# A change to a kernel

A Trainium2 kernel in raw Bass. Each change is traced through the code before it is run; then its result is given, and at the end why.

## The inputs

From the reference program:

~~~python
D_MODEL = 1024
BATCH = 1
SEQ = 512
DEPTH = 2
N_Q_HEADS = 8
N_KV_HEADS = 2
HEAD_DIM = 64
Q_GROUP = N_Q_HEADS // N_KV_HEADS
WINDOW = 128
BLOCK = 128
ROPE_THETA = 500000.0
ROT_DIM = HEAD_DIM // 4
ATTN_WIDTH = N_Q_HEADS * HEAD_DIM
KV_WIDTH = N_KV_HEADS * HEAD_DIM
NEG_INF = -1e30
CONV_WIDTH = D_MODEL // 2
CONV_K = 3
SSM_WIDTH = D_MODEL // 2
SSM_GROUP = 16
SSM_GROUPS = SSM_WIDTH // SSM_GROUP
SSM_STATE = 64
DT_MIN = 1e-3
DT_MAX = 1e-1
N_BRANCH = 3
GATE_WIDTH = N_BRANCH * D_MODEL
FFN_HIDDEN = -(-8 * D_MODEL // (3 * 256)) * 256
NORM_EPS = 1e-6
IN_SIZES = (ATTN_WIDTH, KV_WIDTH, KV_WIDTH, CONV_WIDTH, CONV_WIDTH, CONV_WIDTH, SSM_WIDTH, GATE_WIDTH)
IN_COLS = sum(IN_SIZES)
IN_SPLITS = tuple(int(v) for v in np.cumsum(IN_SIZES)[:-1])
DEPTH_2 = 1
V_DIM = 2 * HEAD_DIM
N_HEADS = D_MODEL // V_DIM
D_QK = 2 * N_HEADS * HEAD_DIM
D_V = N_HEADS * V_DIM
D_CONV = D_MODEL
CONV_WIDTH_2 = 31
D_FF = 4 * D_MODEL
N_BRANCH_2 = 2
N_MOD = 6
Q_BLOCK = 128
def setup_inputs(seed=0):
    out = dict(first_inputs(seed))
    for name, value in second_inputs(seed + 1).items():
        if name != "x":
            out[name + "_2"] = value
    return out
def setup_inputs(seed=0):
    import zlib
    import numpy as np
    out = dict(_drawn_inputs(seed))
    spreads = {}
    factors = {'ssm_a_re': 200.0,
     'lambda_q2_2': 8.0,
     'lambda_k2_2': 8.0,
     'b_gate': 4.754,
     'attn_sinks': 3.469,
     'ssm_a_im': 40.224,
     'ssm_b_re': 55.024,
     'ssm_b_im': 55.296,
     'ssm_c_re': 56.288,
     'ssm_c_im': 55.144,
     'ssm_log_dt': 44.096}
    for name, (base, spread) in spreads.items():
        noise = np.random.default_rng([zlib.crc32(name.encode()), seed]).standard_normal(out[name].shape)
        drawn = base * np.exp(spread * noise) if base else spread * noise
        out[name] = __import__('jax').numpy.asarray(drawn.astype(out[name].dtype))
    for name, factor in factors.items():
        out[name] = (out[name] * factor).astype(out[name].dtype)
    return out
~~~

## The kernel

This version passes the check below. Parts that the changes do not touch are left out, as marked.

~~~python
import concourse.bass as bass
from concourse import mybir
from contextlib import ExitStack, contextmanager
import math
F32 = mybir.dt.float32
F32R = mybir.dt.float32r
ALU = mybir.AluOpType
ACT = mybir.ActivationFunctionType
AX = mybir.AxisListType
P = 128
T = 512
NB = T // P
D = 1024
KD = D // P
DEPTH = 2
EPS = 1e-6
# ... lines 17 to 29 left out
HEADS2, VD = 8, 128
# ... lines 31 to 35 left out
IN_U, IN_K, IN_V, IN_Q, IN_CB, IN_CC, IN_CX, IN_G = 2304, 512, 640, 0, 768, 1280, 1792, 2816
# ... lines 37 to 63 left out
class Count:
    def __init__(self, eng, sem, reached=0):
        self.eng, self.sem, self.base, self.k = eng, sem, 0, reached
    def done(self, ins):
        ins.then_inc(self.sem, 1)
        self.k += 1
        self.eng.wait_ge(self.sem, self.base + self.k)
# ... lines 71 to 81 left out
def build(nc, d):
    with ExitStack() as top:
# ... lines 84 to 87 left out
        def sem(name):
            s = top.enter_context(nc.semaphore(name))
            all_sems.append(s)
            return s
# ... lines 92 to 95 left out
        ident = sb(top, "ident", [P, P])
        band = sb(top, "band", [P, 2 * P])
        ones = sb(top, "ones", [P, 2])
        neg_half = sb(top, "neg_half", [P, 32])
        rstd = sb(top, "rstd", [P, 32])
# ... lines 101 to 109 left out
        ps = top.enter_context(nc.psum_tensor("ps", [P, 8, T], F32))
# ... lines 111 to 134 left out
        dve_step = sem("dve_step")
        act_step = sem("act_step")
        squares = sem("squares")
        square_sum = sem("square_sum")
        sums_done = sem("sums_done")
        mean_done = sem("mean_done")
        rstd_done = sem("rstd_done")
        spread = sem("spread")
# ... lines 143 to 151 left out
        before = [0]
        def place(u, turn0):
            return (before[0] + u) % SLOTS, turn0 + (before[0] + u) // SLOTS
        def load_unit(sp, u, src, turn0=0):
# ... lines 156 to 196 left out
        def multiplied(eng, u, turn0=0):
            s, turn = place(u, turn0)
            eng.wait_ge(used[s], turn + 1)
# ... lines 200 to 202 left out
        def dve_add_squares(dve, steps, sq, before=0, turn=0):
# ... lines 204 to 208 left out
        def pe_sum(pe, sq, bank, sem_in=None, value=0, n_sq=1):
            if sem_in is not None:
                pe.wait_ge(sem_in, value)
            for n in range(NB):
                for kt in range(n_sq):
                    ins = pe.matmul(ps[:, bank, n:n + 1], sq[:, kt, n * P:(n + 1) * P], ones[:, 0:1],
                                    start=kt == 0, stop=kt == n_sq - 1)
            ins.then_inc(sums_done, 1)
        def dve_mean(dve, bank, turn, c_mean, width=NB, div=D):
            dve.wait_ge(sums_done, turn + 1)
            c_mean.done(dve.tensor_scalar(rstd[:, 0:width], ps[:, bank, 0:width], 1.0 / div, EPS, ALU.mult, ALU.add))
        def pool_rsqrt(pool, turn, width=NB):
            pool.wait_ge(mean_done, turn + 1)
            pool.tensor_tensor(rstd[:, 0:width], rstd[:, 0:width], neg_half[:, 0:width], ALU.pow).then_inc(rstd_done, 1)
        def pe_spread(pe, src, bank, sem_in, turn):
            pe.wait_ge(sem_in, turn + 1)
            for n in range(NB):
                ins = pe.matmul(ps[:, bank, n * P:(n + 1) * P], src[:, n:n + 1].to_broadcast([P, P]), ident[:, :],
                                start=True, stop=True)
            ins.then_inc(spread, 1)
# ... lines 229 to 235 left out
        def dve_rest(dve, steps, tiles, gain, h_hi, h_lo, sq, total=0):
# ... lines 237 to 252 left out
        def act_next(act, tiles, gain, hi, sq, ready):
            for kt in tiles:
                ready(kt)
                act.activation(hi[:, kt, :], x[:, kt, :], ACT.Identity, scale=gain[:, kt:kt + 1], bias=0.0).then_inc(next_hi, 1)
                act.activation(sq[kt], x[:, kt, :], ACT.Square).then_inc(next_square, 1)
# ... lines 258 to 265 left out
        def act_keep_row(act, row):
            act.wait_ge(spread, 1)
            act.activation(row, ps[:, SPREAD_BANK, :], ACT.Copy).then_inc(row_kept, 1)
        def act_normed(act, tiles, src, h_hi):
            for kt in tiles:
                act.wait_ge(normed, kt + 1)
                act.activation(h_hi[:, kt, :], src[:, kt, :], ACT.Copy).then_inc(h_hi_done, 1)
# ... lines 273 to 281 left out
        SUM_BANK, SPREAD_BANK = 7, 6
        LAST_MIX_BANK, LAST_DOWN_BANK, SPARE_BANK = 4, 4, 4
        def pe_norm(pe, sq, turn=0):
# ... lines 285 to 353 left out
        prod_lo = sem("prod_lo")
        s_full = sem("s_full")
        s_max = sem("s_max")
        s_exp = sem("s_exp")
        p_ready = sem("p_ready")
        pt_full = sem("pt_full")
        pt_done = sem("pt_done")
        o_full = sem("o_full")
        o_hi = sem("o_hi")
# ... lines 363 to 381 left out
        rstd_kept = sem("rstd_kept")
        x_back = sem("x_back")
        heads_done = sem("heads_done")
        exps_done = sem("exps_done")
        vt_full = sem("vt_full")
        vt_done = sem("vt_done")
        conv_done = sem("conv_done")
# ... lines 389 to 395 stand in the diff
        tap_summed = sem("tap_summed")
        half_w_done = sem("half_w_done")
# ... lines 398 to 420 left out
        def mixer1(l, loaded, rounded, following):
# ... lines 422 to 424 left out
            with ExitStack() as st:
# ... lines 426 to 442 left out
                conv = m[:, 3:5, :]
# ... lines 444 to 466 left out
                def pcol(name, i, w=1):
                    return par[:, P1[name][0] + i:P1[name][0] + i + w]
# ... lines 469 to 473 left out
                def emptied(eng, gi):
                    eng.wait_ge(acc_free[gi % 2], gi // 2 + 1)
                with nc.Block() as block:
                    @block.sync
                    def _(sp):
# ... lines 479 to 497 left out
                        for gi, (name, p) in enumerate(G1):
# ... lines 499 to 507 left out
                            else:
                                at = {"u": IN_U, "kv": IN_K, "q": IN_Q, "cc": IN_CC, "cx": IN_CX, "cb": IN_CB,
# ... lines 510 to 515 left out
                    def _(pool):
                        fractions_at = {START1[SINES_AT_0 + 1]: 0}
                        fractions_at.update({START1[gi] + AHEAD: ct for gi, ct in ANGLES_AT.items() if ct})
                        for un in range(UNITS1 + AHEAD):
                            if un == SLOTS:
                                pool_rsqrt(pool, 0)
                            if un in fractions_at:
                                pool.wait_ge(arg_done, fractions_at[un] + 1)
# ... lines 524 to 527 left out
                    def _(pe):
# ... lines 529 to 552 left out
                        def inputs(ct):
# ... lines 554 to 556 left out
                            for half in range(2):
                                if half:
                                    pe.wait_ge(bu_half, ct + 1)
                                for part in range(2):
                                    for n in range(STEP):
                                        for j in (half, half + 2):
                                            r = slice(32 * j, 32 * j + 32)
                                            w = bT[r, part, ct, :] if n == STEP - 1 else bpow[r, part, n, :]
                                            at = 256 * half + P * part
# ... lines 566 to 799 left out
                        def prod_round(dst, src, scale, wait=True):
                            if wait:
                                n_prod[0] += 1
                                act.wait_ge(prod_ready, n_prod[0])
                            act.activation(dst, src, ACT.Copy, scale=scale).then_inc(prod_hi, 1)
# ... lines 805 to 1048 left out
                        def prod_rest(dst_lo, dst_hi, src, scale):
                            n_prod[0] += 1
                            dve.wait_ge(prod_hi, n_prod[0])
                            if scale == 1.0:
                                pl.done(tt(dst_lo, src, dst_hi.bitcast(F32), ALU.subtract))
                            else:
                                pl.done(stt(dst_lo, src, scale, dst_hi.bitcast(F32), ALU.mult, ALU.subtract))
# ... lines 1056 to 1521 left out
        def ffn2(loaded, rounded):
# ... lines 1523 to 1534 left out
            with ExitStack() as st:
# ... lines 1536 to 1541 left out
                with nc.Block() as block:
# ... lines 1543 to 1648 left out
                    def _(act):
# ... lines 1650 to 1681 left out
                        for kt in range(KD):
# ... lines 1683 to 1686 left out
                            act.activation(sq[:, kt, :], sums[:, kt, :], ACT.Square).then_inc(squares, 1)
# ... lines 1688 to 1690 left out
                    def _(dve):
                        step = Count(dve, dve_step)
                        tt, ts, stt = dve.tensor_tensor, dve.tensor_scalar, dve.scalar_tensor_tensor
# ... lines 1694 to 1699 left out
                        cm = Count(dve, mean_done)
# ... lines 1701 to 1703 left out
                        dve.wait_ge(spread, 1)
# ... lines 1705 to 1739 left out
                        def add_square(kt):
                            dve.wait_ge(squares, KD + kt + 1)
# ... lines 1742 to 1755 left out
                        dve.wait_ge(spread, 2)
# ... lines 1757 to 1774 left out
        at2 = {g: i for i, g in enumerate(G2)}
        COL2 = {"ua": 0, "ub": D, "q": 2 * D, "k": 3 * D, "v": 4 * D, "gc": 5 * D, "ga": 6 * D}
        CONV_AT = 2
        SIDE_TAPS = 6
        FIRST_SIDE = TAPS - SIDE_TAPS
# ... lines 1780 to 1794 stand in the diff
                q, k, gc = b_hi_32, b_lo_32, c_pair_32
                u = sb(st, "m_u", [P, KD, PAD + T])
                conv = sb(st, "m_conv", [P, KD, T])
                vtok = sb(st, "m_vtok", [P, NB, D])
# ... lines 1799 to 1801 left out
                small = sb(st, "m_small", [P, 88])
                ga = sq = ln_tanh = u[:, :, 0:T]
                vT = gc
# ... lines 1805 to 1808 left out
                glu_a, glu_b = q[:, 0:2, :], q[:, 2:4, :]
                gain1, gain_post, neg_lam, head_gain, lam_t = (small[:, 0:8], small[:, 8:16], small[:, 16:17],
# ... lines 1811 to 1816 stand in the diff
                    return par[:, P2[name][0] + i:P2[name][0] + i + w]
                def banks(gi):
                    return ps[:, 2 * (gi % 2):2 * (gi % 2) + 2, :]
                def full(eng, gi):
                    multiplied(eng, 2 * gi + 1)
                def emptied(eng, gi):
                    eng.wait_ge(acc_free[gi % 2], gi // 2 + 1)
                with nc.Block() as block:
                    @block.sync
                    def _(sp):
# ... lines 1827 to 1838 left out
                        for gi in range(len(G2)):
# ... lines 1840 to 1843 left out
                            if gi == at2[("wo", 1)]:
                                sp.wait_ge(spilled, 16)
                                sp.wait_ge(heads_done, HEADS2)
# ... lines 1847 to 1850 left out
                    def _(pool):
                        pool_steps, roped = Count(pool, pool_step), Count(pool, rope_done)
                        summed = Count(pool, tap_summed)
                        for un in range(UNITS2 + AHEAD):
                            if un == 0:
                                pool.wait_ge(mean_done, 1)
# ... lines 1857 to 1859 left out
                            half = (un - 1) // 2 - CONV_AT
                            if un % 2 == 0 and 0 <= half < 2 * KD:
                                for m in range(3):
                                    if half % 2 == 0 and m == 0:
                                        if half:
                                            pool.wait_ge(conv_done, half)
                                        continue
                                    pool.wait_ge(tap_made, 3 * half + m + 1)
                                    first = half % 2 == 0 and m == 1
                                    summed.done(pool.tensor_tensor(tap_sum, tap_prod[0] if first else tap_sum, tap_prod[m],
                                                                   ALU.add))
                            if un % 2 == 1 and 11 <= un // 2 <= 18:
                                i = un // 2 - 11
                                dst = (q if i < 4 else k)[:, 2 * (i % 4):2 * (i % 4) + 2, :]
                                emptied(pool, 8 + i)
                                for o in range(2):
# ... lines 1876 to 1888 stand in the diff
                    @block.tensor
                    def _(pe):
                        for v, sums in enumerate((a_hi_32, a_lo_32)):
                            for n in range(NB):
                                ins = pe.matmul(ps[:, SUM_BANK, NB * v + n:NB * v + n + 1], sums[:, 0, n * P:(n + 1) * P],
                                                ones[:, 0:1], start=True, stop=True)
                        ins.then_inc(sums_done, 1)
                        pe_spread(pe, rstd[:, NB:2 * NB], SPREAD_BANK, rstd_done, 0)
                        h = [(h_hi[:, i, :], h_lo[:, i, :]) for i in range(KD)]
                        def scores(i):
                            hd, n = ITEMS2[i]
                            if i:
                                pe.wait_ge(exps_done, 2 * i)
# ... lines 1902 to 1910 left out
                        def probs(i):
                            hd, n = ITEMS2[i]
# ... lines 1913 to 1915 left out
                            for b in range(n + 1):
                                ins = pe.transpose(ps[:, 6, b * P:(b + 1) * P], pr[:, i % 2, 0, b * P:(b + 1) * P], ident[:, :])
                            ins.then_inc(pt_full, 1)
                        def values(i):
                            hd, n = ITEMS2[i]
                            pe.wait_ge(pt_done, i + 1)
                            if i:
                                pe.wait_ge(o_hi, i)
                            for b in range(n + 1):
                                ins = pe.matmul(ps[:, 7, 0:P], vtok[:, b, hd * P:(hd + 1) * P],
                                                pt[:, i % 2, b * P:(b + 1) * P], start=b == 0, stop=b == n)
                            ins.then_inc(o_full, 1)
                        def slot(i):
                            if 3 <= i:
                                values(i - 3)
                            if 2 <= i < len(ITEMS2) + 2:
# ... lines 1932 to 1968 stand in the diff
                                    if name == "cv" and p == 0:
                                        pe.wait_ge(prod_lo, 4 * i + kt + 1)
                                    if name == "wo" and p == 0:
                                        pe.wait_ge(prod_lo, 8 + 4 * i + kt + 1)
                                multiply_unit(pe, 2 * gi + i, outs, h[4 * i:4 * i + 4], i == 0, i == 1, only=o, ready=ready)
                            if gi == 0:
                                pe.wait_ge(first_root, 1)
                                for n in range(NB):
# ... lines 1977 to 1986 stand in the diff
                                if gi > 9:
                                    pe.wait_ge(rope_sin, 2 * (gi - 9))
# ... lines 1989 to 1991 left out
                            if 17 <= gi <= 20:
# ... lines 1993 to 1996 left out
                                else:
                                    pe.wait_ge(conv_done, 2 * KD)
                                for o in range(2):
                                    for n in range(NB):
                                        ins = pe.transpose(ps[:, 4 + o, n * P:(n + 1) * P],
# ... lines 2002 to 2008 stand in the diff
                        ahead = [rounded]
                        def prefetch(n):
# ... lines 2011 to 2021 left out
                        def exps(i):
                            hd, n = ITEMS2[i]
                            w = (n + 1) * P
                            act.wait_ge(s_max, i + 1)
# ... lines 2026 to 2031 left out
                        def pt_copy(i):
                            hd, n = ITEMS2[i]
                            w = (n + 1) * P
                            act.wait_ge(pt_full, i + 1)
                            act.activation(pt[:, i % 2, 0:w], ps[:, 6, 0:w], ACT.Copy).then_inc(pt_done, 1)
                        def o_copy(i):
                            hd, n = ITEMS2[i]
# ... lines 2039 to 2041 left out
                            act.activation(att[:, hd, n * P:(n + 1) * P], ps[:, 7, 0:P], ACT.Copy).then_inc(o_hi, 1)
                        ed, lt = Count(act, exps_done), Count(act, ln_th)
                        n_prod = [0]
                        def prod_round(dst, src, scale):
                            n_prod[0] += 1
                            act.wait_ge(prod_ready, n_prod[0])
                            act.activation(dst, src, ACT.Copy, scale=scale).then_inc(prod_hi, 1)
                        for gi, (name, p) in enumerate(G2):
# ... lines 2050 to 2059 left out
                            if 0 <= tap_half < 2 * KD:
# ... lines 2061 to 2065 left out
                                for m in range(3):
                                    j = 3 * (tap_half % 2) + m
                                    w = half_w[:, KD * j + kt:KD * j + kt + 1]
# ... lines 2069 to 2095 stand in the diff
                                if p:
                                    act.wait_ge(glu_done, p)
                                act.activation(glu_a, src, ACT.Copy).then_inc(done, 1)
                            elif name == "ub":
                                act.activation(glu_b, src, ACT.Tanh, scale=0.5).then_inc(done, 1)
                            elif name in ("q", "k"):
                                if name == "q" and p == 0:
                                    act.wait_ge(glu_done, 4)
                                act.activation((q if name == "q" else k)[:, two, :], src, ACT.Copy).then_inc(done, 1)
                            elif name == "v":
                                if p == 2:
                                    act.wait_ge(conv_done, 2 * KD)
                                act.activation(vT[:, two, :], src, ACT.Copy).then_inc(done, 1)
# ... lines 2109 to 2113 left out
                            elif name == "wo":
                                act.activation(att[:, two, :], src, ACT.Copy).then_inc(done, 1)
                                emptied(act, gi)
                                for t in (2 * p, 2 * p + 1):
                                    act.activation(conv[:, t, :], att[:, t, :], ACT.Square).then_inc(squares, 1)
                            if 17 <= gi <= 20:
# ... lines 2120 to 2122 left out
                                for o in range(2):
                                    ins = act.activation(dst[:, o, :, :], ps[:, 4 + o, :].rearrange("p (n c) -> p n c", n=NB),
                                                         ACT.Copy)
                                    if o == 0:
# ... lines 2127 to 2142 stand in the diff
                        dve.wait_ge(sums_done, 1)
                        first, second = rstd[:, 0:NB], rstd[:, NB:2 * NB]
                        step.done(ts(rstd[:, 0:2 * NB], ps[:, SUM_BANK, 0:2 * NB], 1.0 / D, None, ALU.mult))
                        step.done(ts(first, first, EPS, None, ALU.add))
                        cm.done(stt(second, first, EPS, second, ALU.mult, ALU.add))
                        dve.wait_ge(spread, 1)
# ... lines 2149 to 2194 left out
                        def maxima(i):
                            hd, n = ITEMS2[i]
# ... lines 2197 to 2204 left out
                        def combine(i):
                            hd, n = ITEMS2[i]
                            w = (n + 1) * P
                            s = stat[i % 2]
                            dve.wait_ge(exps_done, 2 * i + 2)
# ... lines 2210 to 2215 left out
                        pready = Count(dve, prod_ready)
                        pl = Count(dve, prod_lo)
                        def prod_rest(kt, src):
                            n_prod[0] += 1
                            dve.wait_ge(prod_hi, n_prod[0])
                            pl.done(stt(h_lo[:, kt, :], src, 0.5, h_hi[:, kt, :].bitcast(F32), ALU.mult, ALU.subtract))
# ... lines 2222 to 2249 stand in the diff
                                    if gi > 10:
                                        dve.wait_ge(rope_done, 2 * (gi - 11) + o + 1)
                                    rs.done(tt(pt[:, o, :], ps[:, 6 + o, :], sin_t, ALU.mult))
                            for half in range(HALVES):
                                for i in STEPS_AT.get((gi, half), []):
                                    if i < len(ITEMS2):
# ... lines 2256 to 2281 stand in the diff
                                gd.done(stt(u[:, two, PAD:], glu_b, 1.0, glu_a, ALU.add, ALU.mult))
                            if name == "cv":
                                full(dve, gi)
# ... lines 2285 to 2290 stand in the diff
                                    if o:
                                        ins.then_inc(acc_free[gi % 2], 1)
# ... lines 2293 to 2310 stand in the diff
                        dve.wait_ge(x_back, 16)
                        xd = Count(dve, x_done)
                        for kt in range(KD):
                            xd.done(stt(x[:, kt, :], x[:, kt, :], gain_post[:, kt:kt + 1], ps[:, SPREAD_BANK, :],
# ... lines 2315 to 2332 left out
def _consts():
# ... lines 2334 to 2344 left out
    for n, rot, theta in ((1, HD // 4, 500000.0), (2, HD, 10000.0)):
        half = rot // 2
# ... lines 2347 to 2391 left out
        np.broadcast_to(lambdas, (P, 256))], axis=1)
    ins = {"xT": f["x"][0].T, "par1": np.stack(par1), "par2": par2, "const": _consts(),
           "bT": bT.reshape(DEPTH, P, 2, 4, P), "cT": cT.reshape(DEPTH, P, 2, 4, P),
           "bS": bS.reshape(DEPTH, P, 2, 4 * P),
           "gains": np.concatenate([_cols(f[n][l]) for n in ("norm_mix", "norm_ffn") for l in range(DEPTH)], axis=1)}
    for n in ("w_in", "w_attn_o", "w_conv_o", "w_ssm_glu", "w_ssm_o", "w_mix_o", "w_ffn_in", "w_ffn_out"):
        ins[n] = f[n]
# ... lines 2399 to 2414 left out
~~~

## The check

Each version is built for the chip and then run in the instruction-level simulator with its race detector on. The run must end, and the outputs must be finite and agree with the reference within bounds. A version can fail by a data race, a semaphore race, a deadlock, NaN or inf, wrong values, a read of memory that it has not written, or a refusal by the build. The simulator fills memory that was never written with NaN and refuses most reads of bytes that still belong to an earlier tile.

## Change 1, to the kernel above

~~~diff
--- before.py
+++ after.py
@@ -389,7 +389,8 @@
         centred = sem("centred")
         ln_ready = sem("ln_ready")
         ln_th = sem("ln_th")
-        ln_mean = sem("ln_mean")
+        parts = sem("parts")
+        part_kept = sem("part_kept")
         glu_done = sem("glu_done")
         rope_sin = sem("rope_sin")
         tap_made = sem("tap_made")
@@ -1780,15 +1781,21 @@
         TAP_BANK = 5
         FIRST_BANK = 4
         LN_AT = 18
-        ITEM_AT = 21
         ITEMS2 = [(h, n) for h in range(HEADS2) for n in range(NB)]
         HALVES = 4
         N_STEPS = len(ITEMS2) + 3
-        STEPS_AT = {}
-        for _i in range(N_STEPS):
-            _h = 3 + _i
-            STEPS_AT.setdefault((ITEM_AT + _h // HALVES, _h % HALVES), []).append(_i)
-        HEADS_AT = {(at2[("cv", 1 + hd // HALVES)], hd % HALVES): hd for hd in range(HEADS2)}
+        def halves_from(gi, half, values):
+            return {divmod(HALVES * gi + half + n, HALVES): v for n, v in enumerate(values)}
+        STEPS_AT = {at: [i] for at, i in halves_from(LN_AT + 3, 1, range(N_STEPS)).items()}
+        HEADS_AT = halves_from(at2[("cv", 0)], 2, range(HEADS2))
+        CENTRED_AT = halves_from(LN_AT + 2, 3, [range(n, n + 2) for n in range(0, KD, 2)])
+        TANH_AT = halves_from(LN_AT + 3, 1, [range(n, n + 2) for n in range(0, KD, 2)])
+        GATED_AT = halves_from(LN_AT + 4, 0, [range(n, n + 2) for n in range(0, KD, 2)])
+        PRODUCTS_AT = halves_from(at2[("ga", 3)], 2, [range(n, n + 2) for n in range(0, KD, 2)])
+        CV3 = at2[("cv", 3)]
+        SPREADS_AT = {(CV3 - 1, 3): range(0, 2), (CV3, 0): range(2, 4), (CV3, 3): range(4, 8)}
+        HEAD_BANK = [4, 6, 4, 6, 5, 7, 4, 6]
+        KEEP_AT = {(LN_AT, 1): (0, SUM_BANK), (LN_AT + 1, 3): (1, SUM_BANK), (CV3 - 2, 3): (2, 4), (CV3 - 1, 3): (3, 5)}
         def mixer2(loaded, rounded, following):
             with ExitStack() as st:
                 h_hi, h_lo = a_hi, a_lo
@@ -1811,6 +1818,8 @@
                                                                small[:, 17:18], small[:, 18:22])
                 stat = [small[:, 24 + 16 * b:40 + 16 * b] for b in range(2)]
                 in_range = small[:, 56:88]
+                pick = small[:, 22:23]
+                of_parts = [sq[:, 7, :], sq[:, 0, :], k[:, 0, :], k[:, 1, :]]
                 tap_sum, tap_prod = gc[:, 4, :], [gc[:, 5 + m, :] for m in range(3)]
                 half_w = pr[:, 1, 1, 256:256 + SIDE_TAPS * KD]
                 def pcol(name, i=0, w=1):
@@ -1876,13 +1885,17 @@
                                     pool.wait_ge(rope_sin, 2 * i + o + 1)
                                     pool_steps.done(pool.tensor_tensor(dst[:, o, :], dst[:, o, :], cos_t, ALU.mult))
                                     roped.done(pool.tensor_tensor(dst[:, o, :], dst[:, o, :], pt[:, o, :], ALU.add))
-                            if un == 2 * (LN_AT + 3):
+                            if un == 2 * (LN_AT + 3) + 1:
                                 pool_rsqrt(pool, 1)
-                            if un == 2 * at2[("wo", 1)]:
-                                pool_rsqrt(pool, 2, width=32)
+                            if un in (2 * CV3 + 2, 2 * CV3 + 4):
+                                r = (un - 2 * CV3 - 2) // 2
+                                these = slice(16 * r, 16 * r + 16)
+                                pool.wait_ge(mean_done, 3 + r)
+                                pool.tensor_tensor(rstd[:, these], rstd[:, these], neg_half[:, these], ALU.pow)\
+                                    .then_inc(rstd_done, 1)
                             if un >= rounded:
                                 rest_unit(pool, un)
-                        pool_rsqrt(pool, 3)
+                        pool_rsqrt(pool, 4)
                         for kt in range(1, KD, 2):
                             pool.wait_ge(x_done, 3 * (kt // 2) + 3)
                             pool.tensor_tensor(x[:, kt, :], x[:, kt, :], q[:, kt, :], ALU.add).then_inc(x_done_odd, 1)
@@ -1932,37 +1945,77 @@
                                 probs(i - 2)
                             if i < len(ITEMS2):
                                 scores(i)
+                        def sum_parts(src, tiles, bank):
+                            for n, kt in enumerate(tiles):
+                                g = slice(32 * (n % 4), 32 * (n % 4) + 32)
+                                ins = pe.matmul(ps[g, bank, :], ones[:, 0:1].to_broadcast([P, 32]), src[:, kt, :],
+                                                start=n < 4, stop=n >= len(tiles) - 4)
+                            ins.then_inc(parts, 1)
+                        def head_parts(r, bank):
+                            pe.wait_ge(squares, KD + 4 * r + 4)
+                            pe.wait_ge(exps_done, 2 * len(ITEMS2))
+                            sum_parts(conv, range(4 * r, 4 * r + 4), bank)
+                        def head_columns(r, bank):
+                            pe.wait_ge(part_kept, 3 + r)
+                            for n in range(NB):
+                                ins = pe.matmul(ps[:, bank, 4 * n:4 * n + 4], of_parts[2 + r][:, n * P:(n + 1) * P],
+                                                ident[:, 0:P:32], start=True, stop=True)
+                            ins.then_inc(sums_done, 1)
+                        def spread_head(hd):
+                            pe.wait_ge(rstd_kept, 1 + hd // 4)
+                            bank = HEAD_BANK[hd]
+                            if hd == 0:
+                                pe.wait_ge(part_kept, 3)
+                            elif hd == 1:
+                                pe.wait_ge(o_hi, len(ITEMS2))
+                            elif hd == 4:
+                                pe.wait_ge(part_kept, 4)
+                            elif hd in (2, 3):
+                                pe.wait_ge(heads_done, hd - 1)
+                            elif hd in (6, 7):
+                                pe.wait_ge(heads_done, hd - 3)
+                            for n in range(NB):
+                                i = 16 * (hd // 4) + 4 * n + hd % 4
+                                ins = pe.matmul(ps[:, bank, n * P:(n + 1) * P],
+                                                rstd[:, i:i + 1].to_broadcast([P, P]), ident[:, :], start=True, stop=True)
+                            ins.then_inc(spread, 1)
                         for gi, (name, p) in enumerate(G2):
                             if gi >= 2:
                                 emptied(pe, gi - 2)
                             outs = [banks(gi)[:, 0, :], banks(gi)[:, 1, :]]
-                            if gi == LN_AT:
-                                pe.wait_ge(conv_done, 16)
-                                pe.wait_ge(rope_sin, 16)
-                                pe_sum(pe, conv, SUM_BANK, n_sq=KD)
-                            if gi == LN_AT + 2:
-                                pe_sum(pe, sq, SUM_BANK, squares, KD, n_sq=KD)
-                            if name == "wo" and p == 0:
-                                pe.wait_ge(rstd_kept, 1)
-                                for hd in range(HEADS2):
-                                    if hd >= 4:
-                                        pe.wait_ge(heads_done, hd - 3)
+                            for half in range(HALVES):
+                                if (gi, half) == (LN_AT, 0):
+                                    pe.wait_ge(conv_done, 16)
+                                    pe.wait_ge(rope_sin, 16)
+                                    sum_parts(conv, range(KD), SUM_BANK)
+                                if (gi, half) == (LN_AT, 2):
+                                    pe.wait_ge(part_kept, 1)
+                                    pe.matmul(ps[:, SPREAD_BANK, :], pick.to_broadcast([P, P]), of_parts[0], start=True, stop=True)\
+                                        .then_inc(spread, 1)
+                                if (gi, half) == (LN_AT + 1, 3):
+                                    pe.wait_ge(squares, KD)
+                                    sum_parts(sq, range(KD), SUM_BANK)
+                                if (gi, half) == (LN_AT + 2, 1):
+                                    pe.wait_ge(part_kept, 2)
                                     for n in range(NB):
-                                        i = hd * NB + n
-                                        ins = pe.matmul(ps[:, 4 + hd % 4, n * P:(n + 1) * P],
-                                                        rstd[:, i:i + 1].to_broadcast([P, P]), ident[:, :], start=True, stop=True)
-                                    ins.then_inc(spread, 1)
-                            for half in range(HALVES):
+                                        ins = pe.matmul(ps[:, SUM_BANK, n:n + 1], of_parts[1][:, n * P:(n + 1) * P], pick,
+                                                        start=True, stop=True)
+                                    ins.then_inc(sums_done, 1)
+                                if (gi, half) == (LN_AT + 2, 3):
+                                    pe_spread(pe, rstd, SPREAD_BANK, rstd_done, 1)
                                 i, o = half // 2, half % 2
                                 for s in STEPS_AT.get((gi, half), []):
                                     slot(s)
-                                if gi == at2[("cv", 3)] and half == 1:
-                                    pe.wait_ge(squares, 2 * KD)
-                                    pe.wait_ge(o_hi, len(ITEMS2))
-                                    for item, (hd, n) in enumerate(ITEMS2):
-                                        ins = pe.matmul(ps[:, 4, item:item + 1], conv[:, hd, n * P:(n + 1) * P], ones[:, 0:1],
-                                                        start=True, stop=True)
-                                    ins.then_inc(sums_done, 1)
+                                if (gi, half) == (CV3 - 2, 2):
+                                    head_parts(0, 4)
+                                if (gi, half) == (CV3 - 1, 0):
+                                    head_columns(0, 6)
+                                if (gi, half) == (CV3 - 1, 2):
+                                    head_parts(1, 5)
+                                if (gi, half) == (CV3, 0):
+                                    head_columns(1, 7)
+                                for hd in SPREADS_AT.get((gi, half), []):
+                                    spread_head(hd)
                                 def ready(kt):
                                     if gi == 0:
                                         pe.wait_ge(h_lo_done, 4 * i + kt + 1)
@@ -1977,10 +2030,6 @@
                                     ins = pe.matmul(ps[:, FIRST_BANK, n * P:(n + 1) * P],
                                                     rstd[:, n:n + 1].to_broadcast([P, P]), ident[:, :], start=True, stop=True)
                                 ins.then_inc(first_spread, 1)
-                            if gi == LN_AT:
-                                pe_spread(pe, rstd, SPREAD_BANK, ln_mean, 0)
-                            if gi == LN_AT + 2:
-                                pe_spread(pe, rstd, SPREAD_BANK, rstd_done, 1)
                             if 9 <= gi <= 16:
                                 src = (q if gi < 13 else k)[:, 2 * ((gi - 9) % 4):2 * ((gi - 9) % 4) + 2, :]
                                 emptied(pe, gi - 1)
@@ -2002,7 +2051,7 @@
                                                            vT[:, 2 * w + o, n * P:(n + 1) * P], ident[:, :])
                                 ins.then_inc(vt_full, 1)
                         pe_sum(pe, conv, SUM_BANK, square_sum, 1)
-                        pe_spread(pe, rstd, SPREAD_BANK, rstd_done, 3)
+                        pe_spread(pe, rstd, SPREAD_BANK, rstd_done, 4)
                     @block.scalar
                     def _(act):
                         step = Count(act, act_step)
@@ -2069,27 +2118,36 @@
                                     src = u[:, kt, FIRST_SIDE + j:FIRST_SIDE + j + T]
                                     bias = pcol("conv_b", kt) if j == 0 else 0.0
                                     act.activation(tap_prod[m], src, ACT.Identity, scale=w, bias=bias).then_inc(tap_made, 1)
+                            if gi == LN_AT + 1:
+                                for kt in range(KD):
+                                    act.wait_ge(centred, kt + 1)
+                                    act.activation(sq[:, kt, :], conv[:, kt, :], ACT.Square).then_inc(squares, 1)
                             for half in range(HALVES):
+                                if (gi, half) in KEEP_AT:
+                                    n, bank = KEEP_AT[gi, half]
+                                    if n == 2:
+                                        act.wait_ge(s_max, len(ITEMS2))
+                                    act.wait_ge(parts, n + 1)
+                                    act.activation(of_parts[n], ps[:, bank, :], ACT.Copy).then_inc(part_kept, 1)
                                 for s in STEPS_AT.get((gi, half), []):
                                     slot(s)
                                 if half % 2 == 0:
                                     prefetch(2 * gi + 1 + half // 2 + AHEAD)
-                                if gi == at2[("cv", 0)] and half == 0:
-                                    for kt in range(4, KD):
-                                        prod_round(h_hi[:, kt, :], conv[:, kt, :], 0.5)
+                                for kt in TANH_AT.get((gi, half), []):
+                                    act.wait_ge(ln_ready, kt + 1)
+                                    lt.done(act.activation(ln_tanh[:, kt, :], conv[:, kt, :], ACT.Tanh, scale=0.5))
+                                for kt in PRODUCTS_AT.get((gi, half), []):
+                                    multiplied(act, 2 * at2[("ga", 3)] + kt // 4)
+                                    prod_round(h_hi[:, kt, :], conv[:, kt, :], 0.5)
+                                if (gi, half) == (CV3, 3):
+                                    multiplied(act, 2 * CV3)
+                                    for kt in range(4):
+                                        prod_round(h_hi[:, kt, :], gc[:, kt, :], 0.5)
                                 if (gi, half) in HEADS_AT:
                                     hd = HEADS_AT[gi, half]
                                     act.wait_ge(clipped, hd + 1)
                                     act.activation(conv[:, hd, :], conv[:, hd, :], ACT.Square, scale=1.0 / 16.0)\
                                         .then_inc(squares, 1)
-                            if gi == LN_AT + 1:
-                                for kt in range(KD):
-                                    act.wait_ge(centred, kt + 1)
-                                    act.activation(sq[:, kt, :], conv[:, kt, :], ACT.Square).then_inc(squares, 1)
-                            if gi == LN_AT + 3:
-                                for kt in range(KD):
-                                    act.wait_ge(ln_ready, kt + 1)
-                                    lt.done(act.activation(ln_tanh[:, kt, :], conv[:, kt, :], ACT.Tanh, scale=0.5))
                             src = banks(gi)
                             full(act, gi)
                             if name == "ua":
@@ -2127,16 +2185,15 @@
                                         step.done(ins)
                                     else:
                                         ins.then_inc(vt_done, 1)
-                            if gi == at2[("ga", 3)]:
-                                for kt in range(4):
-                                    prod_round(h_hi[:, kt, :], conv[:, kt, :], 0.5)
-                            if gi == at2[("cv", 3)]:
-                                for kt in range(KD):
+                            if gi == CV3:
+                                for kt in range(4, KD):
                                     prod_round(h_hi[:, kt, :], gc[:, kt, :], 0.5)
                     @block.vector
                     def _(dve):
                         step = Count(dve, dve_step)
                         tt, ts, stt = dve.tensor_tensor, dve.tensor_scalar, dve.scalar_tensor_tensor
+                        step.done(dve.tensor_reduce(pick, ident[:, 0:P:32], AX.X, ALU.add))
+                        step.done(ts(pick, pick, 1.0 / D, None, ALU.mult))
                         step.done(stt(gain1, mod[:, 8:16], 1.0, norm_gains[:, 1, :], ALU.add, ALU.mult))
                         step.done(tt(gain1, gain1, norm_gains[:, 0, :], ALU.mult))
                         cm = Count(dve, mean_done)
@@ -2222,28 +2279,32 @@
                         rs = Count(dve, rope_sin)
                         gd, ct = Count(dve, glu_done), Count(dve, centred)
                         lr, hdn = Count(dve, ln_ready), Count(dve, heads_done)
+                        def head_means(r, bank):
+                            these = slice(16 * r, 16 * r + 16)
+                            src = ps[:, bank, 0:16]
+                            dve.wait_ge(sums_done, 3 + r)
+                            step.done(ts(in_range[:, these], src, 2.0 ** 120, None, ALU.is_lt))
+                            step.done(ts(rstd[:, these], src, 2.0 ** 120, 256.0 / VD, ALU.min, ALU.mult))
+                            cm.done(ts(rstd[:, these], rstd[:, these], EPS, None, ALU.add))
+                        def head_roots(r):
+                            these = slice(16 * r, 16 * r + 16)
+                            dve.wait_ge(rstd_done, 3 + r)
+                            Count(dve, rstd_kept, r).done(tt(rstd[:, these], rstd[:, these], in_range[:, these], ALU.mult))
+                        def head_normed(hd):
+                            dve.wait_ge(spread, 3 + hd + 1)
+                            hdn.done(stt(ga[:, hd, :], ga[:, hd, :], head_gain, ps[:, HEAD_BANK[hd], :], ALU.mult, ALU.mult))
                         for gi, (name, p) in enumerate(G2):
                             two = slice(2 * p, 2 * p + 2)
                             src = banks(gi)
                             if CONV_AT <= gi < CONV_AT + 16:
                                 taps(gi - CONV_AT)
                             if gi == LN_AT:
-                                dve.wait_ge(sums_done, 2)
-                                Count(dve, ln_mean).done(ts(rstd[:, 0:NB], ps[:, SUM_BANK, 0:NB], 1.0 / D, None, ALU.mult))
                                 dve.wait_ge(spread, 2)
                                 for kt in range(KD):
                                     ct.done(tt(conv[:, kt, :], conv[:, kt, :], ps[:, SPREAD_BANK, :], ALU.subtract))
                             if gi == LN_AT + 2:
-                                dve_mean(dve, SUM_BANK, 2, cm)
+                                dve_mean(dve, SUM_BANK, 1, cm, div=1.0)
                                 dve.wait_ge(spread, 3)
-                                for kt in range(KD):
-                                    step.done(stt(conv[:, kt, :], conv[:, kt, :], pcol("conv_ln_g", kt),
-                                                  ps[:, SPREAD_BANK, :], ALU.mult, ALU.mult))
-                                    lr.done(ts(conv[:, kt, :], conv[:, kt, :], pcol("conv_ln_b", kt), None, ALU.add))
-                            if gi == LN_AT + 4:
-                                for kt in range(KD):
-                                    dve.wait_ge(ln_th, kt + 1)
-                                    pready.done(stt(conv[:, kt, :], ln_tanh[:, kt, :], 1.0, conv[:, kt, :], ALU.add, ALU.mult))
                             if 10 <= gi <= 17:
                                 dve.wait_ge(c7_full, gi - 9)
                                 for o in range(2):
@@ -2256,26 +2317,40 @@
                                         maxima(i)
                                     if 1 <= i <= len(ITEMS2):
                                         combine(i - 1)
-                                if gi == at2[("cv", 0)] and half == 0:
-                                    for kt in range(4, KD):
-                                        prod_rest(kt, conv[:, kt, :])
-                                if gi == at2[("cv", 1)] and half == 0:
-                                    dve.wait_ge(prod_lo, KD)
-                                    emptied(dve, at2[("ga", 2)])
-                                    emptied(dve, at2[("ga", 3)])
+                                for kt in CENTRED_AT.get((gi, half), []):
+                                    step.done(stt(conv[:, kt, :], conv[:, kt, :], pcol("conv_ln_g", kt),
+                                                  ps[:, SPREAD_BANK, :], ALU.mult, ALU.mult))
+                                    lr.done(ts(conv[:, kt, :], conv[:, kt, :], pcol("conv_ln_b", kt), None, ALU.add))
+                                for kt in GATED_AT.get((gi, half), []):
+                                    dve.wait_ge(ln_th, kt + 1)
+                                    pready.done(stt(conv[:, kt, :], ln_tanh[:, kt, :], 1.0, conv[:, kt, :], ALU.add, ALU.mult))
+                                for kt in PRODUCTS_AT.get((gi, half), []):
+                                    prod_rest(kt, conv[:, kt, :])
+                                if (gi, half) == (CV3 - 1, 0):
+                                    head_means(0, 6)
+                                if (gi, half) == (CV3 - 1, 2):
+                                    head_roots(0)
+                                if (gi, half) == (CV3, 0):
+                                    head_means(1, 7)
+                                if (gi, half) == (CV3, 2):
+                                    head_roots(1)
+                                for hd in SPREADS_AT.get((gi, half), []):
+                                    if hd == 4:
+                                        for kt in range(4):
+                                            prod_rest(kt, gc[:, kt, :])
+                                    head_normed(hd)
+                                    if hd < 6:
+                                        pready.done(tt(gc[:, hd, :], gc[:, hd, :], ga[:, hd, :], ALU.add))
                                 if (gi, half) in HEADS_AT:
+                                    if HEADS_AT[gi, half] == 0:
+                                        dve.wait_ge(prod_lo, KD)
+                                        emptied(dve, at2[("ga", 2)])
+                                        emptied(dve, at2[("ga", 3)])
                                     hd = HEADS_AT[gi, half]
                                     dve.wait_ge(o_hi, NB * (hd + 1))
                                     ts(conv[:, hd, :], att[:, hd, :], 2.0 ** 64, -2.0 ** 64, ALU.min, ALU.max)\
                                         .then_inc(clipped, 1)
                                     step.done(stt(ga[:, hd, :], ga[:, hd, :], 1.0, att[:, hd, :], ALU.add, ALU.mult))
-                            if gi == at2[("cv", 3)]:
-                                dve.wait_ge(sums_done, 4)
-                                step.done(ts(in_range, ps[:, 4, 0:32], 2.0 ** 120, None, ALU.is_lt))
-                                step.done(ts(rstd[:, 0:32], ps[:, 4, 0:32], 2.0 ** 120, 256.0 / VD, ALU.min, ALU.mult))
-                                cm.done(ts(rstd[:, 0:32], rstd[:, 0:32], EPS, None, ALU.add))
-                                dve.wait_ge(rstd_done, 3)
-                                tt(rstd[:, 0:32], rstd[:, 0:32], in_range, ALU.mult).then_inc(rstd_kept, 1)
                             if name == "ub":
                                 emptied(dve, gi - 1)
                                 emptied(dve, gi)
@@ -2285,6 +2360,9 @@
                                 emptied(dve, at2[("gc", p)])
                                 for o in range(2):
                                     t = 2 * p + o
+                                    if gi == CV3 and o:
+                                        for kt in (4, 5):
+                                            prod_rest(kt, gc[:, kt, :])
                                     step.done(ts(gc[:, t, :], gc[:, t, :], 1.0, None, ALU.add))
                                     ins = stt(gc[:, t, :], src[:, o, :], pcol("conv_b_out", t), gc[:, t, :],
                                               ALU.add, ALU.mult)
@@ -2293,18 +2371,10 @@
                                         emptied(dve, gi)
                                     else:
                                         step.done(ins)
-                            if gi == at2[("ga", 3)]:
-                                for kt in range(4):
-                                    prod_rest(kt, conv[:, kt, :])
-                            if gi == at2[("cv", 3)]:
-                                for hd in range(HEADS2):
-                                    dve.wait_ge(spread, 3 + hd + 1)
-                                    hdn.done(stt(ga[:, hd, :], ga[:, hd, :], head_gain, ps[:, 4 + hd % 4, :],
-                                                 ALU.mult, ALU.mult))
+                            if gi == CV3:
+                                for hd in (6, 7):
                                     pready.done(tt(gc[:, hd, :], gc[:, hd, :], ga[:, hd, :], ALU.add))
-                                    if hd:
-                                        prod_rest(hd - 1, gc[:, hd - 1, :])
-                                prod_rest(HEADS2 - 1, gc[:, HEADS2 - 1, :])
+                                    prod_rest(hd, gc[:, hd, :])
                         dve_add_squares(dve, step, conv, 2 * KD, 0)
                         dve_mean(dve, SUM_BANK, 4, cm)
                         dve.wait_ge(spread, 3 + HEADS2 + 1)
~~~

### Trace

1. The diff in order.
   - Semaphores: `ln_mean` goes; `parts` and `part_kept` arrive.
   - Tables: `STEPS_AT`, `HEADS_AT`, `CENTRED_AT`, `TANH_AT`, `GATED_AT`, `PRODUCTS_AT`, `SPREADS_AT` and `KEEP_AT`, all keyed by (gi, half), and `HEAD_BANK`, indexed by head.
   - Storage: `pick` in `small` column 22; `of_parts` over `sq[:, 7]`, `sq[:, 0]`, `k[:, 0]`, `k[:, 1]`.
   - Pool: LN root at unit 43, two 16-wide head roots, last root turn 4.
   - PE: `sum_parts`, `head_parts`, `head_columns`, `spread_head`; sums on banks 7, 4, 5; spreads on bank 6 and `HEAD_BANK`.
   - ACT: copies of parts, tanh and product rounding spread over halves.
   - DVE: `pick`, head means and roots in two rounds, LN affine, gating and products spread over halves.

2. Operands of the new sums. `ps[g, bank, :]` with g = 0:32, 32:64, 64:96, 96:128 and N = 512 fits one bank. For 8 tiles, `start=n < 4` is true once per quadrant, and n = 4..7 accumulate. Could one start clear another group's bits? The Trainium skill's PSUM page puts the zero region at bank × written quadrants, so groups in different quadrants are independent. `pick` is 1/1024 on partitions 0, 32, 64, 96, so the broadcast matmul yields the mean of all eight tiles, each counted once.

3. Scratch of the LN sums. `of_parts[0]` = `sq[:, 7]` is written by ACT after `parts` 1. PE had waited `conv_done` 16 before that sum, so the taps on u are finished. Its reader raises `spread` to 2, and the centred squares overwrite it only after `centred`, which follows that spread. `of_parts[1]` = `sq[:, 0]` is written after `parts` 2, when PE has read sq. It is read before `sums_done` 2, and tanh overwrites it only after `ln_ready`, behind spread 3. Both orders are carried by semaphores.

4. Counts.
   - `sums_done`: first 1, LN 2 (`dve_mean(dve, SUM_BANK, 1, cm, div=1.0)` waits 2), heads 3 and 4, last 5 (turn 4).
   - `mean_done`: 1, 2, 3, 4, 5, against pool waits 2, `3 + r`, 5.
   - `rstd_done`: 1 to 5; head roots wait 3 and 4; the last spread waits 5.
   - `spread`: 1, 2, 3, heads 4..11, last 12 = `3 + HEADS2 + 1`.
   The removed `ln_mean` has no waiter left. The numbers agree.

5. Could the LN chain hang? PE at (19, 3) needs `squares` 8, from ACT at the head of gi 19, fed by DVE at gi 18. PE at (20, 1) needs `part_kept` 2, from ACT at (19, 3). DVE at gi 20 then reduces, pool takes the root at unit 43, and PE spreads at (20, 3). Pool gets to unit 43 after the rest of unit 42; slot depth is in left-out lines, so that pace is not settled here. No printed wait forms a ring.

6. Where attention starts against the LN affine. `STEPS_AT` begins at 4·21 + 1 = 85: step 0 at (21, 1), step 1 at (21, 2), step 2 at (21, 3), last step 34 at 119 = (29, 3). `CENTRED_AT` begins at 83: kt 0-1 at (20, 3), 2-3 at (21, 0), 4-5 at (21, 1), 6-7 at (21, 2). In the earlier version the whole affine stood ahead of the half loop of gi 20, and step 0 was at (21, 3).

7. Bank 6 has two users here. The affine reads it: `step.done(stt(conv[:, kt, :], ..., ps[:, SPREAD_BANK, :], ...))` with `SPREAD_BANK` = 6. The attention writes it: `pe.transpose(ps[:, 6, b * P:(b + 1) * P], ...)` in `probs(i)`. PE's `slot(2)` at (21, 3) calls `probs(0)`, its first such write, columns 0:128. DVE reads columns 0:512, so the bytes overlap.

8. Does something order kt 6-7 before `probs(0)`? DVE at (21, 2) runs the `STEPS_AT` loop first: i = 1, so `maxima(1)` and then `combine(0)`. Only afterwards comes `for kt in CENTRED_AT.get((gi, half), [])` with kt 6 and 7. What `probs(0)` needs is the output of `combine(0)`, the matrix in `pr`; the wait is in left-out lines, with `p_ready` the evident semaphore. That release precedes both bank-6 reads in DVE order, so it does not cover them.

9. Other possible coverings. In `slot(2)`, `probs` runs ahead of `scores(2)`, so the `exps_done` 4 wait comes after the write. That wait would follow `maxima(1)`, itself ahead of kt 6 and 7, anyway. `values` does not run before slot 3. At gi 21 `emptied(pe, 19)` concerns a v tile. The `spread` 3 matmul is PE's own. The later signals `ln_ready` 7 and 8 go to ACT, whose tanh for kt 6-7 is at (22, 0), after PE's slot 2. Weight units for (21, 2) and (21, 3) were prefetched ahead and do not depend on these DVE instructions. The unchanged left-out lines of `probs` served a version in which the `combine` signal already lay behind every LN read; no printed line adds a wait.

10. How real is the overlap? PE can be parked at `probs(0)` waiting for `combine(0)`. When that completes, DVE goes straight to the kt 6 read while PE transposes into the same bank and all four quadrants. The PSUM page names a TensorE write against a VectorE read of one bank × quadrant as a collision, even at disjoint columns. Values for kt 6-7 could also use transposed probabilities as the LN scale.

11. Remaining places, briefly. `head_parts(0, 4)` at (29, 2) waits `exps_done` 64, so bank 4's scores are consumed; squares 12 come from heads 0..3, the last at (29, 1). `head_parts(1, 5)` at (30, 2) waits squares 16, with head 7 at (30, 1). `head_columns(0, 6)` at (30, 0) follows `values(31)`, which waited `pt_done` 32. Head 1 on bank 6 waits `o_hi` 32, and DVE's `head_means(0, 6)` has read the bank before `rstd_kept` 1. Heads 2 and 3 reuse banks 4 and 6 after `heads_done` 1 and 2. `k[:, 0]` is overwritten after `parts` 3, behind all scores. These hold on printed lines.

12. Weighing. The arithmetic and semaphore totals fit. The one fault found is the unordered pair on bank 6: DVE's LN scaling of tiles 6 and 7 against PE's `probs(0)`. It is met before the head-norm changes. The residual doubt is the left-out wait in `probs`. The forecast is a reported data race.

Verdict before the run: it fails with a data race (chance of passing: 14 in 100).

### Result

The version failed with a data race.

~~~text
PsumBankConflict: PSUM bank conflict (core 0): PE WRITE(ps) and the earlier DVE READ(ps) both use PSUM bank 6, partitions 0-31, and nothing orders them: the earlier instruction is DVE instruction #1388 and engine PE is only synchronized with DVE instructions through #1387.
Prior Instruction I-17292 : DVE TensorScalarPtr wait:S[p_ready]>=1 out=[dt.float32@sb_m_conv_set+3072:[[4096, 128], [1, 512]]] in=[dt.float32@sb_m_conv_set+3072:[[4096, 128], [1, 512]], dt.float32@sb_m_par_set+94:[[129, 128], [1, 1]], dt.float32@ps_set+3072:[[4096, 128], [1, 512]]] op0=AluOpType.mult reverse0=False op1=AluOpType.mult reverse1=False apply_transpose=False is_tensor_scalar_addr=False is_scalar_tensor_tensor=True is_tensor_tensor_scan=False negate_second_output=False  update:S[dve_step]++1
Current Instruction I-14589 :  PE Matmult wait:S[p_ready]>=1 out=[dt.float32@ps_set+3072:[[4096, 128], [1, 128]]] in=[dt.float32@sb_ident_set:[[128, 128], [1, 128]], dt.float32@sb_m_pr_set:[[2048, 128], [1, 128]]] start_tensor_calc=True stop_tensor_calc=True is_transpose=True tile_size=(128, 128) tile_position=(0, 0)  update:S[pt_full]++1
~~~

## Trying a fix

Step 8 found this: DVE #1388 is the kt 6 affine read of bank 6 (`sb_m_conv_set+3072`), just after #1387, whose `p_ready` 1 releases `probs(0)`'s transpose. PE must also wait for `ln_ready` 8, raised after the last such read; `p_ready` can stay where it is.

~~~diff
--- before.py
+++ after.py
@@ -1943,4 +1943,6 @@
                                 values(i - 3)
                             if 2 <= i < len(ITEMS2) + 2:
+                                if i == 2:
+                                    pe.wait_ge(ln_ready, KD)
                                 probs(i - 2)
                             if i < len(ITEMS2):
~~~

`ln_ready` reaches 8 at DVE (21, 2), after both bank-6 reads of kt 6 and 7. DVE needs only scores 0 and 1 there, and ACT's `exps(0)` of the first; PE issues both scores before slot 2, so the printed waits form no ring. No count changes. The remaining risk is a second fault in the head-norm half, where the banks 4 to 7 orders hold on printed lines, or in the left-out pace of Pool's units 64 and 66. Chance of passing: 80 in 100.

The patched version passed the check.

The pass bears out that the bank-6 race was the version's only reported fault; the patched version was not run on a chip. The patch cures the race: `probs(0)` now follows all eight affine reads. The wait also covers the last `conv_ln_b` add, one DVE instruction beyond the final read. The change's half-by-half tables stay whole.

## Why change 1 failed

The deciding rule is the message's: two engines on one PSUM bank and partitions need an order. A signal covers only what its engine had finished, or had waited for, before raising it. Before the change every LN read preceded the first `combine`, so its release of the transpose covered them too. The Trainium skill's PSUM page says an actual overlap raises `PSUM_COLLISION` and returns wrong data to colliding reads, so a chip would meet the fault when the two overlap in time. A transpose that lands before a read would also give tile 6 or 7 wrong scales in columns 0:128, overlap or not.

The trace in hindsight. The forecast before the run was right. Steps 7 and 8 decided it: they name the bank and put `combine(0)` ahead of kt 6 and 7 on DVE. Step 8's `p_ready` and step 9's claim of no further covering wait in `probs` rested on left-out lines; the message bears both out. The gi values in step 11 rest on the unprinted `G2`. Step 5's doubt about pool pace is settled in the simulator: the failing run got past that chain to `probs(0)`, and the patched version ran to its end, so the later head roots are reached as well.

To carry over. When work on one engine is split and interleaved with another chain that uses the same PSUM bank, check for each remaining bank read whether some wait that the next writer has passed, directly or through another engine, lies behind that read. A signal raised before the read does not cover it.
